# A change to a kernel

A Trainium2 kernel in raw Bass. Each change is traced through the code before it is run; then its result is given, and at the end why.

## The inputs

From the reference program:

~~~python
D_MODEL = 2048
BATCH = 1
SEQ = 256
DEPTH = 1
GLA_HEADS = 4
GLA_DK = (D_MODEL // 2) // GLA_HEADS
GLA_DV = D_MODEL // GLA_HEADS
GLA_GATE_RANK = 16
GLA_GATE_NORMALIZER = 16.0
GLA_CHUNK = 64
MLA_HEADS = 16
MLA_Q_RANK = D_MODEL // 4
MLA_KV_RANK = 512
MLA_NOPE = 128
MLA_ROPE = 64
MLA_V = 128
ROPE_THETA = 10000.0
Q_BLOCK = 128
FFN_HIDDEN = ((8 * D_MODEL // 3 + 255) // 256) * 256
NORM_EPS = 1e-6
N_MOD = 6
IN_WIDTHS = (GLA_HEADS * GLA_DK, GLA_HEADS * GLA_DK, GLA_HEADS * GLA_DV, GLA_HEADS * GLA_DV,
             GLA_GATE_RANK, MLA_Q_RANK, MLA_KV_RANK, MLA_ROPE, D_MODEL, D_MODEL)
IN_TOTAL = sum(IN_WIDTHS)
DEPTH_2 = 2
MEM_LEN = 256
HEAD_DIM = 128
MIX_W = D_MODEL
MEM_HEADS = 4
MEM_W = MEM_HEADS * HEAD_DIM
POOL_W = MIX_W - MEM_W
POOL_WINDOWS = (2, 4, 8, 16)
POOL_GROUPS = len(POOL_WINDOWS)
POOL_GC = POOL_W // POOL_GROUPS
NSA_W = MIX_W - MEM_W
NSA_HEADS = NSA_W // HEAD_DIM
NSA_KV_HEADS = 4
NSA_GROUP = NSA_HEADS // NSA_KV_HEADS
CMP_LEN = 32
def setup_inputs(seed=0):
    out = dict(first_inputs(seed))
    for name, value in second_inputs(seed + 1).items():
        if name != "x":
            out[name + "_2"] = value
    return out
def setup_inputs(seed=0):
    import zlib
    import numpy as np
    out = dict(_drawn_inputs(seed))
    spreads = {}
    factors = {'norm_mix_g': 8.0,
     'gla_onorm_g': 8.0,
     'mla_q_norm_g': 8.0,
     'mla_kv_norm_g': 8.0,
     'norm_ffn_g': 8.0,
     'mem_norm_g_2': 8.0,
     'a_pool_scale_2': 2.737,
     'kv_norm_g_2': 8.0,
     'cmp_pe_2': 4.339}
    for name, (base, spread) in spreads.items():
        noise = np.random.default_rng([zlib.crc32(name.encode()), seed]).standard_normal(out[name].shape)
        drawn = base * np.exp(spread * noise) if base else spread * noise
        out[name] = __import__('jax').numpy.asarray(drawn.astype(out[name].dtype))
    for name, factor in factors.items():
        out[name] = (out[name] * factor).astype(out[name].dtype)
    return out
~~~

## The kernel

This version passes the check below. Parts that the changes do not touch are left out, as marked.

~~~python
import math
from contextlib import ExitStack
import numpy as np
import concourse.bass as bass
from concourse import mybir
F32 = mybir.dt.float32
F32R = mybir.dt.float32r
I32 = mybir.dt.int32
ALU = mybir.AluOpType
ACT = mybir.ActivationFunctionType
AX = mybir.AxisListType
P = 128
S = 256
TT = S // P
D = 2048
DC = D // P
NT = 512
BLK = NT // P
EPS = 1e-6
GLA_H, GLA_DK, GLA_DV, RANK = 4, 256, 512, 16
LEVELS = 7
# ... lines 22 to 25 left out
MEM_H, HD = 4, 128
POOL_W, POOL_G, POOL_GC = 1536, 4, 384
NSA_H, NSA_G = 12, 4
CMP_LEN, CMP_STRIDE, CMP_HID = 32, 16, 256
NCMP = (S - CMP_LEN) // CMP_STRIDE + 1
NEG = -1e30
W_Q, W_K, W_V, W_G = 0, 1024, 2048, 4096
# ... lines 33 to 52 left out
VECTORS = {}
# ... lines 54 to 58 left out
    VECTORS[_n] = (_at, _w)
    _at += _w
VEC_W = _at
def constants():
# ... lines 63 to 91 left out
        right = i % (2 * m) >= m
        g[:, 0, l] = g[:, 1, l] = np.where(right, (s >= mid) & (s <= i), (s > i) & (s < mid)) / 16.0
        g[:, 2, l] = (s // (2 * m) == i // (2 * m)) & (s % (2 * m) < m) & right
    g[:, 0, LEVELS] = (s > i) / 16.0
    g[:, 1, LEVELS] = (s <= i) / 16.0
# ... lines 97 to 118 stand in the diff
PRODUCTS += [Product("mla_wo", 4, 4), Product("w_out", 4, 4)]
for _h, _n in enumerate(FFN_PARTS):
    PRODUCTS += [Product(f"ffn_in{_h}", 2 * _n, 4), Product(f"ffn_down{_h}", 4, _n)]
PRODUCTS += [Product("pool_u", 3, 4), Product("pool_zu", 3, 4), Product("pool_qm", 1, 4), Product("pool_zm", 1, 4),
             Product("pool_w", 4, 1, kc=3, width=POOL_GC), Product("pool_out", 4, 4),
             Product("nsa_kc", 1, 4), Product("nsa_vc", 1, 4),
             Product("nsa_ks", 1, 4), Product("nsa_vs", 1, 4, mode="N"),
             Product("nsa_kw", 1, 4), Product("nsa_vw", 1, 4, mode="N"),
             Product("cmp_k1", 1, 4, kc=8, width=CMP_HID, split=False),
             Product("cmp_k2", 1, 1, kc=2, width=HD, split=False),
             Product("cmp_v1", 1, 4, kc=8, width=CMP_HID, split=False),
             Product("cmp_v2", 1, 1, kc=2, width=HD, split=False, mode="C"),
             Product("nsa_q", 3, 4), Product("nsa_gl", 1, 1, kc=16, width=3 * NSA_H, split=False, mode="N"),
             Product("nsa_zq", 3, 4), Product("nsa_qm", 1, 4), Product("nsa_zm", 1, 4),
# ... lines 133 to 153 stand in the diff
NORMS = [Norm("mem0", DC), Norm("mem1", DC), Norm("mix", DC)]
NORMS += [Norm(f"gla{h}", GLA_DV // P, split=False) for h in range(GLA_H)]
NORMS += [Norm("cq", QR // P), Norm("ckv", KVR // P), Norm("ffn", DC), Norm("final1", DC, split=False),
          Norm("pool", DC), Norm("kv", DC), Norm("nsa", DC), Norm("final2", DC, split=False)]
N = {}
_a = _c = 0
for _i, _g in enumerate(NORMS):
    _g.k, _g.a0, _g.c0 = _i, _a, _c
    _a += _g.n // 2
    _c += _g.n * _g.split
    N[_g.name] = _g
ROPES = [("mla_kr", 1), ("mla_q0", BLK), ("mla_q1", BLK), ("nsa_ks", BLK), ("nsa_kw", BLK), ("cmp_k", 1), ("nsa_q", NSA_H)]
ROPE0 = {}
_a = 0
# ... lines 168 to 171 left out
_a = 0
for _g in NORMS:
# ... lines 174 to 177 left out
_a = 0
for _g in PRODUCTS:
    if _g.name in STEPS:
# ... lines 181 to 184 left out
class Steps:
    def __init__(self, eng, sem):
        self.eng, self.sem, self.n = eng, sem, 0
    def wait(self, ins):
        self.n += 1
        ins.then_inc(self.sem, 1)
        self.eng.wait_ge(self.sem, self.n)
def program(nc, A, out):
    with ExitStack() as ctx:
        def sem(name):
            return ctx.enter_context(nc.semaphore(name))
        base = (nc.sbuf_base + 63) // 64 * 64
        arena = ctx.enter_context(nc.sbuf_tensor("arena", [P, (nc.sbuf_usable_end - base - 64) // 4], F32))
        KB = 1024
        RAW, WHI, WLO, XB, HB, OB, BIG, SMALL = (k * KB for k in (0, 32, 48, 64, 80, 112, 144, 192))
        def at(name, off, shape, dt=F32):
            return nc.alloc_sbuf_tensor_at(name, shape, dt, offset=base + off)
        w_raw = [at(f"w_raw{i}", RAW + 8 * KB * i, [P, 2048]) for i in range(4)]
        w_hi = [at(f"w_hi{i}", WHI + 8 * KB * i, [P, 2048], F32R) for i in range(2)]
        w_lo = [at(f"w_lo{i}", WLO + 8 * KB * i, [P, 2048], F32R) for i in range(2)]
# ... lines 205 to 212 left out
        mem_k_out = at("mem_k_out", BIG + 16 * KB, [P, 2, BLK, S])
        mem_v_out = at("mem_v_out", BIG + 24 * KB, [P, 2, TT, NT])
# ... lines 215 to 232 left out
        gate_b = at("gate_b", BIG, [P, DC, S])
# ... lines 234 to 261 left out
        kc = at("kc", BIG, [P, NSA_G, S])
# ... lines 263 to 280 left out
        cols = keep("cols", [P, VEC_W])
        mod = keep("mod", [P, 6 * DC])
        gain_eff = keep("gain_eff", [P, 2, DC])
        c_act = keep("c_act", [P, DC])
        rope_cos = keep("rope_cos", [P, S])
        rope_sin = keep("rope_sin", [P, S])
        rstd = keep("rstd", [P, S])
        var = keep("var", [P, S])
# ... lines 289 to 294 stand in the diff
        tile_ps = [ctx.enter_context(nc.psum_tensor(f"tile_ps{i}", [P, 1024], F32)) for i in range(2)]
        misc_ps = [ctx.enter_context(nc.psum_tensor(f"misc_ps{i}", [P, 1024], F32)) for i in range(2)]
        bank = [misc_ps[i // 2][:, (i % 2) * 512:(i % 2 + 1) * 512] for i in range(4)]
        def cst(name):
            a, w = CONST[name]
            return const[:, a:a + w]
        def vec(name, i=0, n=1):
            a, _ = VECTORS[name]
            return cols[:, a + i:a + i + n]
        ident, ones = cst("ident"), cst("ones")
# ... lines 305 to 308 left out
        SCRATCH, SOURCE, DEST, GAIN = {}, {}, {}, {}
# ... lines 310 to 325 left out
        mem_store = [nc.dram_tensor(f"mem_store{i}", (P, 2, 1024), F32, kind="Internal").ap() for i in range(2)]
        landed = [sem(f"landed{i}") for i in range(4)]
        cut_hi = sem("cut_hi")
        cut_lo = sem("cut_lo")
# ... lines 330 to 335 stand in the diff
        ld_pos, ld_gla, ld_gk = sem("ld_pos"), sem("ld_gla"), sem("ld_gk")
        ld_mkv, st_mkv, st_out = sem("ld_mkv"), sem("st_mkv"), sem("st_out")
        vec_turned, vec_ready, c_ready = sem("vec_turned"), sem("vec_ready"), sem("c_ready")
        turned = sem("turned")
        turn_out = [sem(f"turn_out{i}") for i in range(2)]
        nm_sq, nm_acc, nm_var, nm_std = sem("nm_sq"), sem("nm_acc"), sem("nm_var"), sem("nm_std")
        nm_t, nm_hi, nm_lo, nm_plain = sem("nm_t"), sem("nm_hi"), sem("nm_lo"), sem("nm_plain")
        tab_arg, tab_ready = sem("tab_arg"), sem("tab_ready")
        rp_rot, rp_done = sem("rp_rot"), sem("rp_done")
        z_ready, z_abs, la_ready = sem("z_ready"), sem("z_abs"), sem("la_ready")
        gl_e, gl_ex, gl_qk, gl_att = sem("gl_e"), sem("gl_ex"), sem("gl_qk"), sem("gl_att")
        gl_red, gl_o, gl_out = sem("gl_red"), sem("gl_o"), sem("gl_out")
        at_s, at_masked, at_max, at_exp = sem("at_s"), sem("at_masked"), sem("at_max"), sem("at_exp")
        at_p, at_t, at_pt, at_o, at_fin = (sem(f"at_{n}") for n in ("p", "t", "pt", "o", "fin"))
        pl_t, pl_hi, pl_lo = sem("pl_t"), sem("pl_hi"), sem("pl_lo")
        zp_ready = sem("zp_ready")
        def rows(w, chunks=None):
            return w.rearrange("(c p) n -> p c n", p=P)
        w_in = rows(A["w_in"][0])
        ada_w, w_out = rows(A["ada_w"][0]), rows(A["w_out"][0])
        gla_wo, mla_wo = rows(A["gla_wo"][0]), rows(A["mla_wo"][0])
# ... lines 357 to 362 left out
        def plain(w, col):
            return lambda i, tb, g, q: (w[:, g.kc * q:g.kc * (q + 1), bass.ds(i * (g.body * NT) + col + tb * NT, NT)]
                                        if g.turns > 1 else w[:, g.kc * q:g.kc * (q + 1), col + tb * NT:col + tb * NT + NT])
# ... lines 366 to 369 left out
        def ffn_rows(part):
            c0 = sum(FFN_PARTS[:part]) * BLK
            def src(i, tb, g, q):
                cs = slice(c0 + 4 * q, c0 + 4 * q + 4)
                if g.turns > 1:
                    return ffn_down[:, cs, bass.ds(i * (g.body * NT) + tb * NT, NT)]
                return ffn_down[:, cs, tb * NT:tb * NT + NT]
# ... lines 377 to 383 stand in the diff
               "mla_kr": lambda i, tb, g, q: w_in[:, :, W_KR:W_KR + ROPE],
               "gate_b": plain(w_in, W_GB), "mla_wo": plain(mla_wo, 0), "w_out": plain(w_out, 0),
               "pool_u": plain(a_in, 0), "pool_zu": plain(a_in, POOL_W), "pool_qm": plain(a_in, 2 * POOL_W),
               "pool_zm": plain(a_in, 2 * POOL_W + MEM_H * HD),
               "pool_w": lambda i, tb, g, q: rows(A["a_w_pool_2"][0, tb]),
               "pool_out": plain(out_2[0], 0), "nsa_out": plain(out_2[1], 0),
# ... lines 390 to 405 left out
        def turns(eng, g, peel_last=False):
# ... lines 407 to 414 left out
        def per(i, n):
            return 0 if isinstance(i, int) and i == 0 else i * n
        def all_taken(eng, g):
            for b in range(2):
                n = (g.t1 - b + 1) // 2
                if n:
                    eng.wait_ge(taken[b], n)
        def tile_is_done(eng, g, i, tb):
            eng.wait_ge(piece_done, g.p0 + (tb + 1) * g.kp + per(i, g.body * g.kp))
# ... lines 424 to 429 stand in the diff
            units = []
            for h in range(HALF_H):
                r = slice(64 * (h % 2), 64 * (h % 2) + 64)
                for tt in range(TT):
                    q = slice(tt * P, tt * P + P)
# ... lines 435 to 441 left out
        def mem_units():
            return [dict(scores=[(mem_q[:, h, tt * P:tt * P + P], mem_k[:, h, :])], nk=S, scale=HD ** -0.5, add=None,
                         gate=None, mul=None, v=[mem_v[:, j, h * P:(h + 1) * P] for j in range(TT)], first=True,
                         last=True, chunk=12 + h, q=slice(tt * P, tt * P + P), z=mem_z[:, h, tt * P:tt * P + P])
                    for h in range(MEM_H) for tt in range(TT)]
        def nsa_units():
            units = []
            for h in range(NSA_H):
                g = h // (NSA_H // NSA_G)
                gv = slice(g * HD, (g + 1) * HD)
                for tt in range(TT):
# ... lines 453 to 455 left out
                    units.append(dict(common, scores=[(nsa_q[:, h, q], k_cmp[:, g * NCMP:(g + 1) * NCMP])], nk=NCMP,
                                      add=cst("cmp_add")[:, tt * NCMP:(tt + 1) * NCMP],
                                      mul=cst("cmp_mul")[:, tt * NCMP:(tt + 1) * NCMP],
                                      gate=gates[:, tt, 3 * h:3 * h + 1], v=[v_cmp[:, gv]], first=True, last=False))
                    for b, (k, v) in enumerate(((ks, vs), (kw, vw))):
                        units.append(dict(common, scores=[(nsa_q[:, h, q], k[:, g, 0:nk])], nk=nk,
                                          add=cst("causal")[:, 2 * P - nk:2 * P], mul=None,
# ... lines 463 to 476 left out
        def _(sp):
            x_in, mem_in = A["x"][0], A["mem_2"][0]
            sp.dma_start(const[:], A["const"]).then_inc(ld_const, 16)
            n_vec = 0
            for name, (at0, w) in VECTORS.items():
# ... lines 482 to 486 left out
                while done < w:
                    r, t = (at0 + done) % P, (at0 + done) // P
                    n = min(P - r, w - done)
                    sp.dma_start(vec_rows[r:r + n, t, :], v[done:done + n]).then_inc(ld_vec, 16)
                    n_vec += 1
                    done += n
# ... lines 493 to 508 stand in the diff
                                parts = [(dst[:, c], src[:, c]) for c in range(g.kc)]
                            elif name == "mla_kr":
# ... lines 511 to 526 stand in the diff
                sp.dma_start(mem_store[i][:, 1], mem_v_out[:, i].rearrange("p t n -> p (t n)")).then_inc(st_mkv, 16)
            load("gla_q")
            load("gla_k")
            load("gla_v")
            load("gla_gk")
            sp.wait_ge(nm_lo, N["mix"].c0 + DC)
            sp.dma_start(gla_const[:].rearrange("p a b c -> p (a b c)"), A["gla_const"]).then_inc(ld_gla, 16)
            sp.dma_start(gk_w[:], A["gla_gk_w"][0]).then_inc(ld_gk, 16)
            sp.dma_start(gk_b[:], A["gla_gk_b"]).then_inc(ld_gk, 16)
            for name in ("gla_g", "gate_a", "gla_wo", "mla_cq", "mla_ckv", "mla_kr", "gate_b"):
# ... lines 537 to 550 left out
            for tt in range(TT):
                for b in range(2):
                    sp.wait_ge(turn_out[b], TURNS_BEFORE_OUT + tt + 1)
                sp.dma_start(out[0, tt * P:(tt + 1) * P, :], out_rows[:, tt]).then_inc(st_out, 16)
            sp.wait_ge(st_out, 32)
            sp.wait_ge(st_mkv, 64)
        @block.gpsimd
        def _(pool):
            for i, name in enumerate(("positions", "positions_2")):
                if i:
                    pool.wait_ge(at_t, U0["mem_a"] + len(UNITS["mem_a"]))
                pool.dma_start(probs[:, 2, :].bitcast(I32), A[name].broadcast_to([P, S])).then_inc(ld_pos, 16)
        @block.tensor
        def _(pe):
            def mm(o, l, r, start, stop):
                return nc.tensor.matmul(o, l, r, start=start, stop=stop, skip_group_check=True)
            def product(name, x_hi, x_lo=None, ready=()):
                g = G[name]
                for s_, v_ in ready:
                    pe.wait_ge(s_, v_)
                for i, _ in turns(pe, g):
                    for tb in range(g.body):
                        ps, tk = psum_tile(g, tb)
                        use = (g.t0 + tb) // 2
                        if use:
                            pe.wait_ge(tk, use + per(i, g.body // 2))
                        for q in range(g.kp):
                            p = g.p0 + tb * g.kp + q
                            if g.split:
                                s_ = g.s0 + tb * g.kp + q
                                pe.wait_ge(cut_lo, s_ + 1 + per(i, g.body * g.kp))
# ... lines 582 to 589 stand in the diff
                                begin, end = k == 0, k == g.kp * g.kc - 1
                                for a, (wi, xx) in enumerate(passes):
                                    first, final = begin and a == 0, end and a == len(passes) - 1
                                    xk = xx(tb, k)
                                    if g.mode == "T":
                                        n = xk.shape[-1]
                                        pad = 1 if n == 1 else S
                                        for b in range((g.width + P - 1) // P):
                                            m = min(P, g.width - b * P)
                                            last = mm(ps[0:m, b * pad:b * pad + n], w[wi][:, c, b * P:b * P + m], xk,
                                                      first and (b * pad) % 512 == 0, final)
                                    elif g.mode == "N":
                                        for tt in range(TT):
                                            last = mm(ps[:, tt * 512:tt * 512 + g.width],
                                                      xk[:, tt * P:(tt + 1) * P], w[wi][:, c, :], first, final)
                                    else:
                                        for gg in range(NSA_G):
                                            last = mm(ps[0:NCMP, gg * HD:(gg + 1) * HD],
# ... lines 608 to 613 stand in the diff
                n = N[name]
                for j in range(n.n // 2):
                    pe.wait_ge(nm_sq, n.a0 + j + 1)
                    if j == 0 and n.k:
                        pe.wait_ge(nm_var, n.k)
                    for e in range(2):
                        last = mm(bank[0][:, 0:S], ones, SCRATCH[name][0][:, j % 2, e * S:(e + 1) * S],
                                  j == 0 and e == 0, j == n.n // 2 - 1 and e == 1)
                    last.then_inc(nm_acc, 1)
            def rotate(name, rot, chunks):
                for j, t in enumerate(chunks):
# ... lines 625 to 627 left out
                    mm(bank[1 + k % 2][:, 0:t.shape[-1]], rot, t, True, True).then_inc(rp_rot, 1)
            def attention(name):
                us, u0, f0 = UNITS[name], U0[name], FIN0[name]
                n, fins = len(us), f0
                for s_ in range(n + 3):
                    if s_ < n:
# ... lines 634 to 636 left out
                        for e, (l, r) in enumerate(u["scores"]):
                            last = mm(bank[s_ % 2][:, 0:u["nk"]], l, r, e == 0, e == len(u["scores"]) - 1)
                        last.then_inc(at_s, 1)
                    if 0 <= s_ - 2 < n:
# ... lines 641 to 644 left out
                        for j in range(len(u["v"])):
                            k = min(P, u["nk"] - j * P)
                            last = nc.tensor.transpose(bank[2][0:k, j * P:(j + 1) * P],
                                                       probs[:, (u0 + e) % 3, j * P:j * P + k], ident)
                        last.then_inc(at_t, 1)
                    if 0 <= s_ - 3 < n:
# ... lines 651 to 654 left out
                        for j, v in enumerate(u["v"]):
                            k = min(P, u["nk"] - j * P)
                            last = mm(bank[3][:, 0:P], v, probs_t[0:k, (u0 + e) % 2, j, :],
                                      u["first"] and j == 0, u["last"] and j == len(u["v"]) - 1)
                        fins += u["last"]
                        last.then_inc(at_o, 1)
            pe.wait_ge(ld_const, 16)
            pe.wait_ge(ld_vec, 16 * N_VEC_DMA)
            for t in range(3):
                n = min(P, VEC_W - t * P)
                last = nc.tensor.transpose(bank[0][:, t * P:t * P + n], vec_rows[0:n, t, :], ident[0:n, 0:n])
            last.then_inc(vec_turned, 1)
            for k in range(8):
# ... lines 668 to 672 left out
                for c in range(4):
                    for tt in range(TT):
                        last = nc.tensor.transpose(tile_ps[k % 2][:, c * S + tt * P:c * S + (tt + 1) * P],
                                                   src[:, tt, (k % 4 * 4 + c) * P:(k % 4 * 4 + c + 1) * P], ident)
                last.then_inc(turned, 1)
            pe.wait_ge(vec_ready, 1)
# ... lines 679 to 684 stand in the diff
            product("mem_k0", *h, ready=done("mem0"))
            product("mem_v0", *h)
# ... lines 687 to 693 stand in the diff
            product("gla_v", *h)
            product("gla_gk", of(h_hi32), of(h_lo32))
            all_taken(pe, G["gla_gk"])
            pe.wait_ge(ld_gk, 32)
            for tt in range(TT):
                for e in range(2):
                    half = slice(e * 512, (e + 1) * 512)
                    mm(misc_ps[tt][:, half], gk_t[0:RANK, tt * P:(tt + 1) * P], gk_w[:, half], True, False)
                    last = mm(misc_ps[tt][:, half], ones[0:1, :], gk_b[:, half], False, True)
                last.then_inc(z_ready, 1)
            def decays(e):
# ... lines 705 to 710 left out
                for c in range(2):
                    last = mm(misc_ps[e % 2][:, c * 512:(c + 1) * 512],
                              log_a[:, tt, (2 * hd + d) * P:(2 * hd + d + 1) * P],
                              gla_const[:, tt, 4 * c:4 * c + 4, :], True, True)
                last.then_inc(gl_e, 1)
            def gla_scores(k):
# ... lines 717 to 720 left out
                for l in range(GLA_SLOTS):
                    for d in range(2):
# ... lines 723 to 726 left out
                        last = mm(tile_ps[0][:, l * P:(l + 1) * P], kk, qq, l % 4 == 0 and d == 0, d == 1)
                if tt:
                    if hd:
                        pe.wait_ge(gl_out, hd)
                    for d in range(2):
                        last = mm(tile_ps[1][:, 0:P], k_across[:, d, :], q_lev[:, d, LEVELS, :], d == 0, d == 1)
                last.then_inc(gl_att, 1)
            def gla_output(hd):
                pe.wait_ge(gl_red, 2 * hd + 2)
                for c in range(BLK):
                    v = slice(hd * GLA_DV + c * P, hd * GLA_DV + (c + 1) * P)
                    mm(tile_ps[1][:, c * S:(c + 1) * S], gla_v[:, 0, v], gla_att[:, 0:2, :], c % 2 == 0, False)
                    last = mm(tile_ps[1][:, c * S + P:(c + 1) * S], gla_v[:, 1, v], gla_att[:, 2, :], False, True)
# ... lines 740 to 826 left out
            pe.wait_ge(nm_plain, PLAIN_BEFORE["final2"] + DC)
            for k in range(4):
# ... lines 829 to 831 left out
                for c in range(8):
                    last = nc.tensor.transpose(tile_ps[k % 2][:, c * P:(c + 1) * P],
                                               x[:, k % 2 * 8 + c, k // 2 * P:(k // 2 + 1) * P], ident)
                last.then_inc(turned, 1)
        @block.scalar
# ... lines 837 to 858 stand in the diff
                            take(i, tb, g, ps, tk)
            def copy_to(dst, func=ACT.Copy, scale=1.0, pre=()):
                def take(i, tb, g, ps, tk):
                    for s_, v_ in pre:
# ... lines 863 to 871 left out
                    f(d, src, func, scale=scale).then_inc(tk, 1)
# ... lines 873 to 895 left out
            def attention(name):
                us, u0 = UNITS[name], U0[name]
                n = len(us)
                for s_ in range(n + 2):
# ... lines 900 to 905 left out
                    if 0 <= s_ - 2 < n:
# ... lines 907 to 912 left out
                        f(probs_t[0:r, k % 2, 0:nv, :], bank[2][0:r, 0:nv * P].rearrange("p (a b) -> p a b", a=nv),
                          ACT.Copy).then_inc(at_pt, 1)
            def tables(k):
                act.wait_ge(tab_arg, k + 1)
                f(rope_sin[:], probs[:, 1, :], ACT.Sin).then_inc(tab_ready, 1)
                f(rope_cos[:], probs[:, 0, :], ACT.Sin, scale=-1.0, bias=half_pi).then_inc(tab_ready, 1)
            for k in range(8):
                if k % 2 == 0:
                    act.wait_ge(turned, k + 1)
                    dst = x if k >= 4 else mem_t
                    f(dst[:, k % 4 * 4:k % 4 * 4 + 4, :], tile_ps[0][:].rearrange("p (a b) -> p a b", a=4),
                      ACT.Copy).then_inc(turn_out[0], 1)
            act.wait_ge(vec_ready, 1)
            f(c_act[:], vec("c", 0, DC), ACT.Silu).then_inc(c_ready, 1)
            tables(0)
            act.wait_ge(turn_out[0], 4)
            act.wait_ge(turn_out[1], 4)
            norm("mem0")
            for li in range(2):
                if li:
# ... lines 933 to 939 stand in the diff
            product("gla_q", copy_to(pair(0), scale=GLA_DK ** -0.5, pre=stored))
            product("gla_k", copy_to(pair(2)))
            product("gla_v", copy_to(columns(gla_v)))
            product("gla_gk", copy_to(lambda i, tb, g: gk_t[0:RANK, :]))
            for tt in range(TT):
                act.wait_ge(z_ready, tt + 1)
                la = log_a[:, tt, :]
                own.wait(f(la, misc_ps[tt][:], ACT.Abs))
                own.wait(f(la, la, ACT.Exp, scale=-1.0))
# ... lines 949 to 1027 left out
            for n_, kv in enumerate("kv"):
                def hid(i, tb, g, ps, tk):
                    f(hidden[:], ps[:, 0:512].rearrange("p (a b) -> p a b", a=2)[:, :, 0:n60],
                      ACT.Silu).then_inc(tk, 1)
# ... lines 1032 to 1035 left out
            def gate_take(i, tb, g, ps, tk):
                f(gates[:], ps[:].rearrange("p (a b) -> p a b", a=2)[:, :, 0:3 * NSA_H], ACT.Sigmoid).then_inc(tk, 1)
# ... lines 1038 to 1046 left out
            for k in (0, 2):
                act.wait_ge(turned, 8 + k + 1)
                f(out_rows[:, k // 2, 0:1024], tile_ps[0][:], ACT.Copy).then_inc(turn_out[0], 1)
        @block.vector
        def _(dve):
            v = nc.vector
# ... lines 1053 to 1076 stand in the diff
                dve.wait_ge(tile_step, STEP0[g.name] + k * tb + j + 1 + per(i, k * g.body))
            def in_chunks(t, n=BLK):
                return t.rearrange("p (a b) -> p a b", a=n)
            def some(t, i, tb, g, n=BLK):
                return t[:, bass.ds(per(i, g.body * n) + tb * n, n), :]
            def split_to(i, tb, g, j, src, hi, lo, tk):
                step(i, tb, g, j, v.tensor_copy(hi, src))
                v.tensor_tensor(lo, src, f32(hi), ALU.subtract).then_inc(tk, 1)
            def norm(name):
                n = N[name]
                src, gain = SOURCE[name], GAIN[name]
                dve.wait_ge(nm_acc, n.a0 + n.n // 2)
                if n.k:
                    dve.wait_ge(nm_std, n.k)
                v.tensor_scalar(var[:], bank[0][:, 0:S], 1.0 / (n.n * P), EPS, ALU.mult, ALU.add).then_inc(nm_var, 1)
                dve.wait_ge(nm_std, n.k + 1)
                own.wait(v.reciprocal(rstd[:], rstd[:]))
                if not n.split:
                    for c in range(n.n):
                        v.scalar_tensor_tensor(DEST[name][0][:, c, :], src(c), gain[:, c:c + 1], rstd[:],
                                               ALU.mult, ALU.mult).then_inc(nm_plain, 1)
# ... lines 1098 to 1100 left out
                for c in range(n.n + 1):
# ... lines 1102 to 1106 left out
                    if c:
                        e = c - 1
                        dve.wait_ge(nm_hi, n.c0 + e + 1)
                        if shift is None:
                            ins = v.tensor_tensor(lo[:, e, :], tmp[:, e % 2, :], f32(hi[:, e, :]), ALU.subtract)
                        else:
                            ins = v.scalar_tensor_tensor(lo[:, e, :], tmp[:, e % 2, :], shift[:, e:e + 1],
# ... lines 1114 to 1174 left out
            def tables(k):
# ... lines 1176 to 1180 left out
                own.wait(v.tensor_scalar(t, a, 1.0 / (2 * math.pi), big, ALU.mult, ALU.add))
                own.wait(v.tensor_scalar(t, t, -big, None, ALU.add))
                hi = 6.28125
                mid = float(np.float32(round((2 * math.pi - hi) * 2 ** 20) / 2 ** 20))
                for c in (hi, mid, 2 * math.pi - hi - mid):
                    own.wait(v.scalar_tensor_tensor(a, t, -c, a, ALU.mult, ALU.add))
                pi = 3.1415925
                own.wait(v.tensor_scalar(a, a, pi, -pi, ALU.min, ALU.max))
                v.scalar_tensor_tensor(t, a, -1.0, a, ALU.mult, ALU.max).then_inc(tab_arg, 1)
# ... lines 1190 to 1194 left out
            v.tensor_copy(cols[:], bank[0][:, 0:VEC_W]).then_inc(vec_ready, 1)
            for k in range(8):
                if k % 2:
                    dve.wait_ge(turned, k + 1)
                    dst = x if k >= 4 else mem_t
                    v.tensor_copy(dst[:, k % 4 * 4:k % 4 * 4 + 4, :], in_chunks(tile_ps[1][:])).then_inc(turn_out[1], 1)
            dve.wait_ge(ld_const, 16)
# ... lines 1202 to 1224 stand in the diff
            product("gla_v")
            product("gla_gk")
            for tt in range(TT):
                dve.wait_ge(z_abs, tt + 1)
                v.scalar_tensor_tensor(log_a[:, tt, :], misc_ps[tt][:], 0.0, log_a[:, tt, :],
                                       ALU.min, ALU.subtract).then_inc(la_ready, 1)
            all_taken(dve, G["gla_gk"])
            for k in range(2 * GLA_H):
# ... lines 1233 to 1235 left out
                for d in range(2):
# ... lines 1237 to 1243 left out
                    v.tensor_tensor(k_lev[:, d, 0:LEVELS, :], kk.broadcast_to([P, LEVELS, P]), ex[:, 0:LEVELS, :],
                                    ALU.mult).then_inc(gl_qk, 1)
# ... lines 1246 to 1252 left out
                v.tensor_reduce(gla_att[:, 2 * tt, :], tile_ps[0][:].rearrange("p (l i) -> p i l", l=GLA_SLOTS),
                                AX.X, ALU.add).then_inc(gl_red, 1)
# ... lines 1255 to 1258 left out
            def gated(i, tb, g, ps, tk):
                dve.wait_ge(silu_ready, g.t0 - G["gla_g"].t0 + tb + 1 + per(i, g.body))
# ... lines 1261 to 1265 left out
            def gla_merge(i, tb, g, ps, tk):
                tile_is_done(dve, g, i, tb)
                m = some(merged, i, tb, g)
                v.tensor_tensor(m, m, in_chunks(ps[:]), ALU.mult).then_inc(tk, 1)
            all_taken(dve, G["gate_a"])
            product("gla_wo", gla_merge)
            product("mla_cq")
# ... lines 1273 to 1278 stand in the diff
            rotate("mla_kr", [k_rope[:, :]])
            for hf in range(2):
                product(f"mla_qn{hf}")
                product(f"mla_qr{hf}")
                rotate(f"mla_q{hf}", [mla_qr[:, c, :] for c in range(BLK)])
# ... lines 1284 to 1311 left out
            def up(i, tb, g, ps, tk):
# ... lines 1313 to 1321 left out
                s0 = STEP0[g.name] + k * (tb // 2)
# ... lines 1323 to 1431 left out
    A = {name[3:]: nc.dram_tensor(name, a.shape, mybir.dt.from_np(a.dtype), kind="ExternalInput").ap()
         for name, a in arrays.items()}
# ... lines 1434 to 1437 left out
~~~

## The check

Each version is built for the chip and then run in the instruction-level simulator with its race detector on. The run must end, and the outputs must be finite and agree with the reference within bounds. A version can fail by a data race, a semaphore race, a deadlock, NaN or inf, wrong values, a read of memory that it has not written, or a refusal by the build. The simulator fills memory that was never written with NaN and refuses most reads of bytes that still belong to an earlier tile. The race detector takes semaphore waits and drains, with what follows from them, as order. Queue order serves between TensorE's matmuls and transposes, except in the row-tile case below; on another engine it does not order a compute instruction's write after an earlier compute instruction's read, whatever the distance. It also counts as data races, when nothing orders them, two engines on one PSUM bank and 32-partition quadrant, reads included; two matmuls from different row tiles of one tiling mode into one bank and quadrant; and two Pool instructions in which different Q7 cores both read or both write the same 16 partitions, the cores being counted from each operand's start partition. A wait on an engine's compute instruction covers its earlier compute instructions. Most reads of SBUF or PSUM bytes last written under another tensor's name are refused, padding included.

## Change 1, to the kernel above

~~~diff
--- before.py
+++ after.py
@@ -97,22 +97,24 @@
     g[:, 2, LEVELS] = s == i
     return c, g.reshape(P, GLA_CONST_W)
 class Product:
-    def __init__(self, name, tiles, kp, kc=4, width=NT, split=True, mode="T", dmas=1):
+    def __init__(self, name, tiles, kp, kc=4, width=NT, split=True, mode="T", dmas=1, rider=False):
         self.name, self.tiles, self.kp, self.kc, self.width = name, tiles, kp, kc, width
-        self.split, self.mode, self.dmas = split, mode, dmas
+        self.split, self.mode, self.dmas, self.rider = split, mode, dmas, rider
+        self.slots = kp * (2 if rider and mode != "A" else 1)
         for b in (2, 4):
             if (b * kp) % 4 == 0 and tiles % b == 0:
                 break
-        self.body, self.turns = (b, tiles // b) if tiles % b == 0 and (b * kp) % 4 == 0 else (tiles, 1)
-PRODUCTS = [Product("mem_k0", 1, 4), Product("mem_v0", 1, 4, mode="N"),
-            Product("mem_k1", 1, 4), Product("mem_v1", 1, 4, mode="N"),
-            Product("ada", 24, 4, split=False),
+        self.body, self.turns = (b, tiles // b) if tiles % b == 0 and (b * kp) % 4 == 0 and mode != "A" else (tiles, 1)
+PRODUCTS = [Product("ada0", 4, 4, split=False, mode="A", rider=True),
+            Product("mem_k0", 1, 4, rider=True), Product("mem_v0", 1, 4, mode="N", rider=True),
+            Product("mem_k1", 1, 4, rider=True), Product("mem_v1", 1, 4, mode="N", rider=True),
             Product("gla_q", 2, 4), Product("gla_k", 2, 4), Product("gla_v", 4, 4, mode="N"),
             Product("gla_gk", 1, 1, kc=16, width=RANK, split=False),
-            Product("gla_g", 4, 4), Product("gate_a", 4, 4), Product("gla_wo", 4, 4),
+            Product("gla_g", 4, 4, rider=True), Product("gate_a", 4, 4, rider=True),
+            Product("gla_wo", 4, 4, rider=True),
             Product("mla_cq", 1, 4), Product("mla_ckv", 1, 4),
             Product("mla_kr", 1, 1, kc=16, width=P, split=False, dmas=2),
-            Product("gate_b", 4, 4)]
+            Product("gate_b", 4, 4, rider=True)]
 for _h in range(2):
     PRODUCTS += [Product(f"mla_qn{_h}", 2, 1, dmas=4), Product(f"mla_qr{_h}", 1, 1, dmas=4),
                  Product(f"mla_k{_h}", 2, 1, dmas=4), Product(f"mla_v{_h}", 2, 1, mode="N", dmas=4)]
@@ -133,21 +135,28 @@
              Product("nsa_out", 4, 4)]
 G = {}
 LANDED = []
+PE_BEFORE, ADA_BEFORE = [0], [0]
 _in_slot = [0] * 4
-_p = _s = _t = 0
+_p = _s = _t = _a = 0
 for _i, _g in enumerate(PRODUCTS):
-    _g.p0, _g.s0, _g.t0 = _p, _s, _t
-    for _ in range(_g.tiles * _g.kp):
-        _in_slot[len(LANDED) % 4] += 16 * _g.dmas
+    _g.r0, _g.p0, _g.s0, _g.t0, _g.a0 = len(LANDED), _p, _s, _t, _a
+    for _k in range(_g.tiles * _g.slots):
+        _ada = _g.mode == "A" or (_g.rider and _k % 2 == 1)
+        _in_slot[len(LANDED) % 4] += 16 * (1 if _ada else _g.dmas)
         LANDED.append(_in_slot[len(LANDED) % 4])
-    _p += _g.tiles * _g.kp
-    _s += _g.tiles * _g.kp * _g.split
-    _t += _g.tiles
+        PE_BEFORE.append(PE_BEFORE[-1] + (not _ada))
+        ADA_BEFORE.append(ADA_BEFORE[-1] + _ada)
+    if _g.mode != "A":
+        _p += _g.tiles * _g.kp
+        _s += _g.tiles * _g.kp * _g.split
+        _t += _g.tiles
+    _a += _g.tiles * _g.rider
     _g.p1, _g.t1 = _p, _t
     _next = PRODUCTS[_i + 1] if _i + 1 < len(PRODUCTS) else None
     _g.ahead = bool(_g.split and _next and _next.split and (_g.turns == 1 or _next.dmas == 1))
     _g.first_ahead = _i > 0 and PRODUCTS[_i - 1].ahead
     G[_g.name] = _g
+ADA_TILES = _a
 class Norm:
     def __init__(self, name, n, split=True):
         self.name, self.n, self.split = name, n, split
@@ -289,6 +298,8 @@
         probs = keep("probs", [P, 3, S])
         probs_t = keep("probs_t", [P, 2, TT, P])
         stats = keep("stats", [P, 16])
+        ada_acc = [probs[:, 0:2, :].rearrange("p a b -> p (a b)"),
+                   probs_t[:].rearrange("p a b c -> p (a b c)")]
         gates = keep("gates", [P, TT, 3 * NSA_H])
         k_rope = keep("k_rope", [P, S])
         assert small[0] <= (nc.sbuf_usable_end - base), small
@@ -330,6 +341,9 @@
         piece_done = sem("piece_done")
         taken = [sem(f"taken{i}") for i in range(2)]
         silu_ready = sem("silu_ready")
+        ada_step = sem("ada_step")
+        ada_done = sem("ada_done")
+        ada_sum = sem("ada_sum")
         tile_step = sem("tile_step")
         act_step, dve_step = sem("act_step"), sem("dve_step")
         ld_const, ld_vec, ld_x, ld_mem = sem("ld_const"), sem("ld_vec"), sem("ld_x"), sem("ld_mem")
@@ -377,7 +391,7 @@
             return src
         SRC = {"mem_k0": plain(mem_kv[0], 0), "mem_v0": plain(mem_kv[0], NT),
                "mem_k1": plain(mem_kv[1], 0), "mem_v1": plain(mem_kv[1], NT),
-               "ada": plain(ada_w, 0), "gla_q": plain(w_in, W_Q), "gla_k": plain(w_in, W_K),
+               "gla_q": plain(w_in, W_Q), "gla_k": plain(w_in, W_K),
                "gla_v": plain(w_in, W_V), "gla_g": plain(w_in, W_G), "gate_a": plain(w_in, W_GA),
                "gla_gk": lambda i, tb, g, q: w_in[:, :, W_GK:W_GK + RANK],
                "gla_wo": plain(gla_wo, 0), "mla_cq": plain(w_in, W_CQ), "mla_ckv": plain(w_in, W_CKV),
@@ -424,6 +438,10 @@
         def last_taken(eng, g, i, tb):
             t = g.t0 + tb - 1
             eng.wait_ge(taken[t % 2], t // 2 + 1 + per(i, g.body // 2))
+        def ring(g, tb, q):
+            return g.r0 + tb * g.slots + q * (g.slots // g.kp)
+        def ring_ada(g, tb, q):
+            return ring(g, tb, q) + (g.mode != "A")
         def psum_tile(g, tb):
             return tile_ps[(g.t0 + tb) % 2], taken[(g.t0 + tb) % 2]
         def mla_units(hf):
@@ -493,16 +511,32 @@
             assert n_vec == N_VEC_DMA
             sp.dma_start(mem_rows[:], mem_in.rearrange("(t p) d -> p t d", p=P)).then_inc(ld_mem, 16)
             sp.dma_start(x_rows[:], x_in.rearrange("(t p) d -> p t d", p=P)).then_inc(ld_x, 16)
+            def free_slot(g, i, r):
+                if r < 4:
+                    return
+                for s_, before, n in ((piece_done, PE_BEFORE, g.body * g.kp), (ada_done, ADA_BEFORE, g.body * g.kp * g.rider)):
+                    value = before[r - 3]
+                    if g.turns > 1:
+                        value = max(value, before[r - 3 + g.body * g.slots] - n)
+                    if value:
+                        sp.wait_ge(s_, value + per(i, n))
+            def load_ada(g, i, tb, q):
+                r = ring_ada(g, tb, q)
+                col = bass.ds(per(i, g.body * NT) + (g.a0 + tb) * NT, NT)
+                sp.dma_start(w_raw[r % 4][:].rearrange("p (c n) -> p c n", c=4),
+                             ada_w[:, 4 * q:4 * q + 4, col]).then_inc(landed[r % 4], 16)
             def load(name):
                 g = G[name]
                 for i, _ in turns(sp, g):
                     for tb in range(g.body):
                         for q in range(g.kp):
-                            p = g.p0 + tb * g.kp + q
-                            if p >= 4:
-                                sp.wait_ge(piece_done, p - 3 + per(i, g.body * g.kp))
+                            free_slot(g, i, ring(g, tb, q))
+                            if g.mode == "A":
+                                load_ada(g, i, tb, q)
+                                continue
+                            slot = ring(g, tb, q) % 4
                             src = SRC[name](i, tb, g, q)
-                            dst = w_raw[p % 4][:, 0:g.kc * g.width].rearrange("p (c n) -> p c n", c=g.kc)
+                            dst = w_raw[slot][:, 0:g.kc * g.width].rearrange("p (c n) -> p c n", c=g.kc)
                             parts = [(dst, src)]
                             if len(src.shape) == 4:
                                 dst = dst.rearrange("p c (h e) -> p c h e", h=src.shape[2])
@@ -511,16 +545,18 @@
                                 parts = [(dst[:, :, k * ROPE:(k + 1) * ROPE], src) for k in range(2)]
                             assert len(parts) == g.dmas
                             for d_, s_ in parts:
-                                sp.dma_start(d_, s_).then_inc(landed[p % 4], 16)
+                                sp.dma_start(d_, s_).then_inc(landed[slot], 16)
+                            if g.rider:
+                                free_slot(g, i, ring(g, tb, q) + 1)
+                                load_ada(g, i, tb, q)
             def mem_kv_load(i, name, after):
                 sp.wait_ge(piece_done, G[after].p1)
                 if i == 0:
                     sp.wait_ge(st_mkv, 64)
                 sp.dma_start(mem_k[:].rearrange("p h n -> p (h n)"), mem_store[i][:, 0]).then_inc(ld_mkv, 16)
                 sp.dma_start(mem_v[:].rearrange("p t n -> p (t n)"), mem_store[i][:, 1]).then_inc(ld_mkv, 16)
-            for name in ("mem_k0", "mem_v0", "mem_k1", "mem_v1"):
+            for name in ("ada0", "mem_k0", "mem_v0", "mem_k1", "mem_v1"):
                 load(name)
-            load("ada")
             all_taken(sp, G["mem_v1"])
             for i in range(2):
                 sp.dma_start(mem_store[i][:, 0], mem_k_out[:, i].rearrange("p h n -> p (h n)")).then_inc(st_mkv, 16)
@@ -582,8 +618,9 @@
                                 slots = [w_hi[s_ % 2], w_lo[s_ % 2]]
                                 passes = [(0, x_hi), (1, x_hi), (0, x_lo)]
                             else:
-                                pe.wait_ge(landed[p % 4], LANDED[p] + per(i, 16 * g.body * g.kp // 4))
-                                slots, passes = [w_raw[p % 4]], [(0, x_hi)] + ([(0, x_lo)] if x_lo else [])
+                                r = ring(g, tb, q)
+                                pe.wait_ge(landed[r % 4], LANDED[r] + per(i, 16 * g.body * g.slots // 4))
+                                slots, passes = [w_raw[r % 4]], [(0, x_hi)] + ([(0, x_lo)] if x_lo else [])
                             w = [t[:, 0:g.kc * g.width].rearrange("p (c n) -> p c n", c=g.kc) for t in slots]
                             for c in range(g.kc):
                                 k = q * g.kc + c
@@ -608,6 +645,15 @@
                                                       xk[:, gg * NCMP:(gg + 1) * NCMP], w[wi][:, c, :],
                                                       first and gg == 0, final)
                             last.then_inc(piece_done, 1)
+                        if g.rider:
+                            ada_total(g, i, tb)
+            def ada_total(g, i, tb):
+                a = g.a0 + tb
+                pe.wait_ge(ada_done, 4 * (a + 1) + per(i, 4 * g.body))
+                for b in range(BLK):
+                    last = mm(bank[3][:, bass.ds(per(i, BLK * g.body) + BLK * a + b, 1)],
+                              ada_acc[a % 2][:, b * P:(b + 1) * P], ones[:, 0:1], True, True)
+                last.then_inc(ada_sum, 1)
             def of(t, c0=0):
                 return lambda tb, k: t[:, c0 + k, :]
             def norm(name):
@@ -679,6 +725,8 @@
             for b in range(2):
                 pe.wait_ge(turn_out[b], 4)
             norm("mem0")
+            for tb in range(G["ada0"].tiles):
+                ada_total(G["ada0"], 0, tb)
             h = (of(h_hi), of(h_lo))
             o = (of(o_hi), of(o_lo))
             done = lambda n: [(nm_lo, N[n].c0 + N[n].n)]
@@ -687,7 +735,6 @@
             norm("mem1")
             product("mem_k1", *h, ready=done("mem1"))
             product("mem_v1", *h)
-            product("ada", lambda tb, k: c_act[:, k:k + 1], ready=[(c_ready, 1)])
             norm("mix")
             product("gla_q", *h, ready=done("mix"))
             product("gla_k", *h)
@@ -837,22 +884,22 @@
         def _(act):
             own = Steps(act, act_step)
             f = nc.scalar.activation
-            def cut(g, i, s_, p):
-                act.wait_ge(landed[p % 4], LANDED[p] + per(i, 16 * g.body * g.kp // 4))
+            def cut(g, i, s_, p, r):
+                act.wait_ge(landed[r % 4], LANDED[r] + per(i, 16 * g.body * g.slots // 4))
                 if s_ >= 2:
                     act.wait_ge(piece_done, p - 1 + per(i, g.body * g.kp))
-                f(w_hi[s_ % 2][:], w_raw[p % 4][:], ACT.Copy).then_inc(cut_hi, 1)
+                f(w_hi[s_ % 2][:], w_raw[r % 4][:], ACT.Copy).then_inc(cut_hi, 1)
             def product(name, take=None):
                 g = G[name]
                 if g.split and not g.first_ahead:
-                    cut(g, 0, g.s0, g.p0)
+                    cut(g, 0, g.s0, g.p0, g.r0)
                 for i, last in turns(act, g, peel_last=g.split and not g.ahead):
                     for tb in range(g.body):
                         if g.split:
                             for q in range(1, g.kp + 1):
                                 e = tb * g.kp + q
                                 if not (e == g.body * g.kp and last and not g.ahead):
-                                    cut(g, i, g.s0 + e, g.p0 + e)
+                                    cut(g, i, g.s0 + e, g.p0 + e, g.r0 + e * (g.slots // g.kp))
                         if take:
                             ps, tk = psum_tile(g, tb)
                             tile_is_done(act, g, i, tb)
@@ -933,7 +980,6 @@
                     norm("mem1")
                 product(f"mem_k{li}", copy_to(lambda i, tb, g, li=li: mem_k_out[:, li]))
                 product(f"mem_v{li}", copy_to(lambda i, tb, g, li=li: mem_v_out[:, li]))
-            product("ada")
             norm("mix")
             stored = [(st_mkv, 64)]
             pair = lambda c0: (lambda i, tb, g: qk[:, bass.ds(per(i, 2 * g.body) + 2 * tb, 2), c0:c0 + 2, :])
@@ -1053,24 +1099,54 @@
             own = Steps(dve, dve_step)
             def f32(t):
                 return t.bitcast(F32)
-            def cut(g, i, s_, p):
+            def cut(g, i, s_, p, r):
                 dve.wait_ge(cut_hi, s_ + 1 + per(i, g.body * g.kp))
-                v.tensor_tensor(w_lo[s_ % 2][:], w_raw[p % 4][:], f32(w_hi[s_ % 2][:]),
+                v.tensor_tensor(w_lo[s_ % 2][:], w_raw[r % 4][:], f32(w_hi[s_ % 2][:]),
                                 ALU.subtract).then_inc(cut_lo, 1)
             def product(name, take=None):
                 g = G[name]
                 if g.split and not g.first_ahead:
-                    cut(g, 0, g.s0, g.p0)
+                    cut(g, 0, g.s0, g.p0, g.r0)
                 for i, last in turns(dve, g, peel_last=g.split and not g.ahead):
                     for tb in range(g.body):
                         if g.split:
                             for q in range(1, g.kp + 1):
+                                if g.rider:
+                                    ada_piece(g, i, tb, q - 1)
                                 e = tb * g.kp + q
                                 if not (e == g.body * g.kp and last and not g.ahead):
-                                    cut(g, i, g.s0 + e, g.p0 + e)
+                                    cut(g, i, g.s0 + e, g.p0 + e, g.r0 + e * (g.slots // g.kp))
                         if take:
                             ps, tk = psum_tile(g, tb)
                             take(i, tb, g, ps, tk)
+            def ada_piece(g, i, tb, q):
+                a, r = g.a0 + tb, ring_ada(g, tb, q)
+                w = w_raw[r % 4][:].rearrange("p (c n) -> p c n", c=4)
+                acc = ada_acc[a % 2]
+                dve.wait_ge(landed[r % 4], LANDED[r] + per(i, 16 * g.body * g.slots // 4))
+                if q == 0 and a >= 2:
+                    dve.wait_ge(ada_sum, a - 1 + per(i, g.body))
+                for c in range(4):
+                    k = 4 * q + c
+                    if k == 0:
+                        ins = v.tensor_scalar(acc, w[:, c, :], c_act[:, 0:1], None, ALU.mult)
+                    else:
+                        if c == 0:
+                            dve.wait_ge(ada_done, 4 * a + q + per(i, 4 * g.body))
+                        else:
+                            dve.wait_ge(ada_step, 12 * a + 3 * q + c + per(i, 12 * g.body))
+                        ins = v.scalar_tensor_tensor(acc, w[:, c, :], c_act[:, k:k + 1], acc, ALU.mult, ALU.add)
+                    if c < 3:
+                        ins.then_inc(ada_step, 1)
+                    else:
+                        ins.then_inc(ada_done, 1)
+            def take_mod(a0, a1):
+                dve.wait_ge(ada_sum, a1)
+                m = slice(BLK * a0, BLK * a1)
+                own.wait(v.tensor_tensor(mod[:, m], bank[3][:, m], vec("ada_b", 0, 6 * DC)[:, m], ALU.add))
+            def gain(name, k, part):
+                own.wait(v.scalar_tensor_tensor(gain_eff[:, k, :], mod[:, part * DC:(part + 1) * DC], 1.0,
+                                                vec(name, 0, DC), ALU.add, ALU.mult))
             def step(i, tb, g, j, ins):
                 ins.then_inc(tile_step, 1)
                 k = STEPS[g.name]
@@ -1202,23 +1278,22 @@
             tables(0)
             dve.wait_ge(turn_out[0], 4)
             dve.wait_ge(turn_out[1], 4)
+            dve.wait_ge(c_ready, 1)
+            for tb in range(2):
+                for q in range(4):
+                    ada_piece(G["ada0"], 0, tb, q)
             norm("mem0")
+            for tb in range(2, 4):
+                for q in range(4):
+                    ada_piece(G["ada0"], 0, tb, q)
             for li in range(2):
                 if li:
                     dve.wait_ge(piece_done, G["mem_v0"].p1)
                     norm("mem1")
                 product(f"mem_k{li}")
                 product(f"mem_v{li}")
-            def ada_take(i, tb, g, ps, tk):
-                tile_is_done(dve, g, i, tb)
-                a = VECTORS["ada_b"][0]
-                v.tensor_tensor(mod[:, bass.ds(per(i, 4 * g.body) + 4 * tb, 4)], ps[:, 0:4],
-                                cols[:, bass.ds(per(i, 4 * g.body) + a + 4 * tb, 4)], ALU.add).then_inc(tk, 1)
-            product("ada", ada_take)
-            all_taken(dve, G["ada"])
-            for k, (name, part) in enumerate((("norm_mix_g", 1), ("norm_ffn_g", 4))):
-                own.wait(v.scalar_tensor_tensor(gain_eff[:, k, :], mod[:, part * DC:(part + 1) * DC], 1.0,
-                                                vec(name, 0, DC), ALU.add, ALU.mult))
+            take_mod(0, 2 * DC // BLK)
+            gain("norm_mix_g", 0, 1)
             norm("mix")
             product("gla_q")
             product("gla_k")
@@ -1273,6 +1348,8 @@
             product("mla_ckv")
             product("mla_kr")
             product("gate_b")
+            take_mod(2 * DC // BLK, ADA_TILES)
+            gain("norm_ffn_g", 1, 4)
             all_taken(dve, G["mla_kr"])
             norm("cq")
             norm("ckv")
~~~

### Trace

1. Hunks in order.
- `Product` gains `rider` and `slots`. `ada` leaves the list; `ada0` (mode "A") comes first, and eight products become riders.
- The ring tables `r0`, `LANDED`, `PE_BEFORE`, `ADA_BEFORE` and `ADA_TILES` are new.
- `ada_acc` aliases `probs[:, 0:2, :]` and `probs_t`.
- Semaphores `ada_step`, `ada_done`, `ada_sum` are added, and `SRC["ada"]` goes.
- `ring` and `ring_ada` index the four `w_raw` slots.
- SP gets `free_slot` and `load_ada`; `load("ada")` before `all_taken(sp, G["mem_v1"])` is removed.
- PE gets `ada_total` into `bank[3]`, and `product("ada", ...)` goes.
- ACT `cut` takes `r`, and `product("ada")` goes.
- DVE gets `ada_piece`, `take_mod`, `gain`; `ada_take` goes.

2. Ring counts. `ada0` has 4 tiles of 4 slots, so r = 0..15. `mem_k0` starts at r0 = 16 with 8 slots: product pieces at 16, 18, 20, 22 and ada pieces at 17, 19, 21, 23. `mem_v0`, `mem_k1`, `mem_v1` start at 24, 32, 40, and `gla_q` at 48. For r = 4, `ADA_BEFORE[1]` = 1, so the load waits for the ada piece in slot 0. For r = 20, `PE_BEFORE[17]` = 1 names piece 16. Both name the right previous owner of the slot.

3. Does the `max` in `free_slot` over-wait in a loop? `gla_g` has body 2, 16 slots a trip, n = 8. At its first slot on trip 0, the window holds 3 earlier PE pieces plus 7, so the wait rises by 2 to pieces in r0-3 and r0-2, which are already loaded. On trip 1 the ada wait asks for all 8 of trip 0; the last sits in r0+15, loaded earlier, and DVE runs `ada_piece(g, i, tb, q - 1)` before the cut ahead. No cycle here.

4. Accumulator counts. Tile a makes 12 `ada_step` and 4 `ada_done` increments. For q = 0, c = 1 the wait is 12a+1; for q = 1, c = 0 it is 4a+1. Both name the instruction just before on DVE. Reuse of `acc` at tile a waits `ada_sum` a-1, that is PE's read of tile a-2. Tile 23 gives `ada_sum` = 24 = `ADA_TILES` (4 + 4 + 16). The counts close.

5. `bank[3]` is the upper half of `misc_ps[1]`. Columns run to 96, inside 512. Each `start=True` matmul clears bits over the bank but leaves other columns' data, as the Trainium skill's PSUM page states, so finished columns survive. The gate matmuls also write this bank, but PE reaches them after `nm_lo` of "mix", which DVE signals after `take_mod(0, 8)`. The first half is read out in time. The GLA lines between are partly left out.

6. `ada_acc[0]` covers `probs` rows 0 and 1, which ACT reads in `tables(0)` as `f(rope_sin[:], probs[:, 1, :], ACT.Sin)`. What orders DVE's first write after those reads? `dve.wait_ge(c_ready, 1)` names the Silu, which ACT issues before `tables(0)`; `turn_out` is earlier still. No printed wait on `tab_ready` stands between. Lines 1190 to 1194, right after DVE's `tables` body, are left out and could hold one. This is a possible race, not closed by the printed lines.

7. Next, the neighbours of the removed `ada`. `_g.ahead = bool(_g.split and _next and _next.split and (_g.turns == 1 or _next.dmas == 1))`. Earlier, `mem_v1` was followed by `ada` with `split=False`, so `mem_v1.ahead` was False. Now `mem_v1` is followed by `gla_q` (split), and `mem_v1.turns` is 1. So `mem_v1.ahead` becomes True and `gla_q.first_ahead` True.

8. What does ACT do in `product("mem_v1", ...)`? body = 1, kp = 4. For q = 1, 2, 3 it cuts pieces at r = 42, 44, 46. At q = 4, e = 4 equals `g.body * g.kp`; the guard `not (e == g.body * g.kp and last and not g.ahead)` is now True. ACT therefore issues `cut(g, i, g.s0 + 4, g.p0 + 4, g.r0 + 8)` with r = 48, whose first line is `act.wait_ge(landed[r % 4], LANDED[r] + ...)`: slot 0 must hold `gla_q`'s first piece. Only after this loop comes `if take:`, `tile_is_done`, and the copy that increments `tk`.

9. When does SP load r = 48? SP runs `for name in ("ada0", "mem_k0", "mem_v0", "mem_k1", "mem_v1"): load(name)`, then `all_taken(sp, G["mem_v1"])`, then the `mem_store` DMAs, then `load("gla_q")`. `ada0` is mode "A" and adds nothing to `_t`, so the four mem tiles are t = 0..3 and `mem_v1.t1` = 4. `all_taken` waits `taken[0]` >= 2 and `taken[1]` >= 2. Tile 3 is `mem_v1`, on `taken[1]`; its second increment is ACT's copy of `mem_v1`.

10. Can another DMA satisfy ACT's wait? `landed[0]` is raised by r = 0, 4, ..., 44 (12 transfers, 192), while `LANDED[48]` is 208. No other load uses that semaphore before `gla_q`. Can another engine raise `taken[1]`? `mem_v1`'s take is `copy_to` on ACT, and DVE calls `product(f"mem_v{li}")` with no take. Neither wait can be met: SP waits for ACT's copy, and ACT waits for SP's load.

11. Did the old order escape this? With `mem_v1.ahead` False, ACT skipped the cut at e = 4 and took the tile at once, and `gla_q`'s first cut came after `norm("mix")`. So the cycle is new. PE and DVE follow: DVE's own cut waits `cut_hi` for that piece and never reaches `take_mod`.

12. Remaining places. The new matmul reads `ada_acc` from SBUF and `ones[:, 0:1]`, one column into PSUM, which is legal. `take_mod` has one PSUM input. `c_act[:, k:k + 1]` is an fp32 per-partition scalar written before `c_ready`. These close.

13. Weighing. The SP–ACT cycle at the boundary of `mem_v1` and `gla_q` follows from printed lines alone and holds on every schedule. The unordered write to `probs` would come earlier in the run, but hangs on left-out lines, so it ranks below. The forecast is a hang: SP stopped at `all_taken(sp, G["mem_v1"])`, ACT at the `landed` wait of its cut ahead.

Verdict before the run: it deadlocks (chance of passing: 3 in 100).

### Result

The version deadlocked.

~~~text
DeadlockException: Deadlock detected!
simulate(): machine quiescent with 8 timeline(s) still parked — deadlock:
  Core 0: SP waits for ACT, ACT waits for SP.
  The program has branches, so an instruction said to be still to come may never run.
  Core 0: SP is stuck at I-285 (DMACopy, kernel.py:562): taken1 (Sem108) is 1 and must be >= 2. ACT I-17385 (Activation, kernel.py:919) would add 1, but comes 2 instructions after I-17382, where ACT is stuck; 43 more instructions would add to it.
  Core 0: ACT is stuck at I-17382 (EventSemaphore, just before kernel.py:891): landed0 (Sem100) is 192 and must be >= 208. SP I-291 (DMACopy, kernel.py:548) would add 16, but comes 5 instructions after I-285, where SP is stuck; 82 more instructions would add to it.
  Core 0: PL is stuck at I-2144 (DMACopy, kernel.py:598): at_t (Sem159) is 0 and must be >= 40. PE I-6976 (Matmult, kernel.py:693) would add 1, but comes 3666 instructions after I-2913, where PE is stuck; 119 more instructions would add to it.
  Core 0: DVE is stuck at I-20247 (TensorTensor, kernel.py:1104): cut_hi (Sem104) is 16 and must be >= 17. ACT I-17383 (Activation, kernel.py:891) would add 1, but comes 1 instruction after I-17382, where ACT is stuck; 273 more instructions would add to it.
  Core 0: PE is stuck at I-2913 (EventSemaphore, just before kernel.py:602): nm_sq (Sem132) is 16 and must be >= 17. ACT I-17387 (Activation, kernel.py:932) would add 1, but comes 3 instructions after I-17382, where ACT is stuck; 67 more instructions would add to it.
~~~

## Trying a fix

Steps 7 to 10 found this: `landed0` at 192 of 208 holds ACT, `taken1` at 1 of 2 holds SP. `mem_v1.ahead` must be False again, since only SP's `all_taken` stands at that boundary. Step 6's likely unordered overwrite of `probs` also gets a wait.

~~~diff
--- before.py
+++ after.py
@@ -154,5 +154,5 @@
     _g.p1, _g.t1 = _p, _t
     _next = PRODUCTS[_i + 1] if _i + 1 < len(PRODUCTS) else None
-    _g.ahead = bool(_g.split and _next and _next.split and (_g.turns == 1 or _next.dmas == 1))
+    _g.ahead = bool(_g.split and _next and _next.split and (_g.turns == 1 or _next.dmas == 1) and _g.name != "mem_v1")
     _g.first_ahead = _i > 0 and PRODUCTS[_i - 1].ahead
     G[_g.name] = _g
@@ -1280,4 +1280,5 @@
             dve.wait_ge(turn_out[1], 4)
             dve.wait_ge(c_ready, 1)
+            dve.wait_ge(tab_ready, 2)
             for tb in range(2):
                 for q in range(4):
~~~

ACT now takes `mem_v1` before any wait for `gla_q`, so SP passes `all_taken`; `gla_q` cuts its own first piece on ACT and DVE. The `tab_ready` wait needs only `tables(0)`, whose argument DVE has already sent, so it adds no cycle. The risk lies in the later riders, where `bank[3]` meets left-out lines of the GLA code; the printed counts there close, which makes a pass likely. Chance of passing: 80 in 100.

The patched version passed the check.

The run confirms that the deadlock is cured: ACT takes `mem_v1` before it waits for `gla_q`'s load. The patched version was not run on a chip. It gives up that one cut ahead. "`mem_v1.ahead` must be False again" is too strong: by the printed code SP could instead load `gla_q`'s first piece before its `all_taken`, though that was not tried. "only SP's `all_taken` stands at that boundary" is false: the four `mem_store` DMAs and DVE's `take_mod` stand there too. The `tab_ready` wait guessed at left-out lines; untested alone, it is not proven needed.

## Why change 1 failed

A cycle of waits is final when every other instruction that raises either semaphore comes behind one of the stuck waits; the code's program order shows that here. Before the change `ada`, with `split=False`, followed `mem_v1`, so ACT took that tile before cutting any piece of `gla_q`. A chip would hang too: the Trainium skill's page on debugging hangs lists unsatisfiable semaphore waits as a cause.

The trace in hindsight. The forecast was right, and steps 7 to 10 decided it; they hold. Three side remarks are wrong or inexact. Step 1 calls `LANDED` new, but the table stood there before; the change only fills it by ring position. Step 5 calls what `take_mod(0, 8)` reads the first half, but 8 of 24 tiles, 32 of 96 columns, is a third. In step 4 the wait 4a+1 names the previous write of `acc`, which in a rider may have a `cut` between it and the waiting instruction. Step 6's possible race on `probs`, between ACT's `tables(0)` reads and DVE's first `ada_piece`, rested on left-out lines. The patched version orders the two with its `tab_ready` wait, so its pass does not tell whether the race was there without it. Step 5 leaned partly on left-out GLA lines for `bank[3]`; the pass supports it in the simulator.

To carry over. When a product's follower in a chain with cut-ahead changes, by removal, insertion, reordering or a changed `split`, recompute `ahead` for it. Then check whether the load now awaited early sits behind a wait on something that the cutting engine does only after that cut, such as taking the product's own tile.
